# A change to a kernel

A Trainium2 kernel in raw Bass. Each change is traced through the code before it is run; then its result is given, and at the end why.

## The inputs

From the reference program:

~~~python
D_MODEL = 1024
BATCH = 1
SEQ = 512
DEPTH = 1
D_CONV = D_MODEL // 2
CONV_WIDTH = 31
M_INNER = D_MODEL // 2
M_HEADS = 4
M_HEAD_DIM = M_INNER // M_HEADS
QK_CONV_WIDTH = 4
CHUNK = 64
N_GROUPS = 4
E_PER_GROUP = 8
N_EXPERTS = N_GROUPS * E_PER_GROUP
TOP_K = 2
D_EXPERT = D_MODEL // 2
EXPERT_ROWS = 128
RMS_EPS = 1e-6
LN_EPS = 1e-5
IN_WIDTHS = (D_CONV, D_CONV, M_INNER, M_INNER, M_INNER, M_INNER, M_HEADS, M_HEADS, D_MODEL, D_MODEL)
D_IN = 2 * D_CONV + 4 * M_INNER + 2 * M_HEADS + 2 * D_MODEL
DEPTH_2 = 2
N_A_LAYERS = DEPTH_2 // 2
N_B_LAYERS = DEPTH_2 - N_A_LAYERS
A_HEADS = 8
A_DK = 128
A_DV = 128
A_CONV = 4
A_CHUNK = 64
A_QK = A_HEADS * A_DK
A_V = A_HEADS * A_DV
A_IN = 2 * A_QK + 2 * A_V + 2 * A_HEADS
B_HEADS = 16
B_KV_HEADS = 4
B_GROUP = B_HEADS // B_KV_HEADS
B_DH = 64
B_WINDOW = 128
B_BLOCK = 128
FFN_DIM = 2816
FFN_CONV = 3
EPS = 1e-6
_drawn_inputs = setup_inputs
def setup_inputs(seed=0):
    out = dict(first_inputs(seed))
    for name, value in second_inputs(seed + 1).items():
        if name != "x":
            out[name + "_2"] = value
    return out
def setup_inputs(seed=0):
    import zlib
    import numpy as np
    out = dict(_drawn_inputs(seed))
    spreads = {}
    factors = {'g_norm1': 6.671,
     'conv_dw_b': 5.256,
     'conv_ln_g': 8.0,
     'conv_ln_b': 6.669,
     'qk_conv_b': 7.338,
     'm_norm_g': 8.0,
     'g_norm2': 3.239,
     'b_rg': 8.0,
     'b_re': 8.0,
     'kv_norm_2': 3.631,
     'kv_b_2': 3.668,
     'b_norm_2': 6.147,
     'b_b_q_2': 8.0,
     'b_b_o_2': 9.834,
     'f_conv_b_2': 2.992,
     'b_sinks_2': 7.7}
    for name, (base, spread) in spreads.items():
        noise = np.random.default_rng([zlib.crc32(name.encode()), seed]).standard_normal(out[name].shape)
        drawn = base * np.exp(spread * noise) if base else spread * noise
        out[name] = __import__('jax').numpy.asarray(drawn.astype(out[name].dtype))
    for name, factor in factors.items():
        out[name] = (out[name] * factor).astype(out[name].dtype)
    return out
~~~

## The kernel

This version passes the check below. Parts that the changes do not touch are left out, as marked.

~~~python
from contextlib import ExitStack
import numpy as np
import concourse.bass as bass
from concourse import mybir
ALU = mybir.AluOpType
ACT = mybir.ActivationFunctionType
AX = mybir.AxisListType.X
F32 = mybir.dt.float32
F32R = mybir.dt.float32r
I32 = mybir.dt.int32
P = 128
D = 1024
# ... lines 13 to 55 left out
CONSTS = [("ident", P), ("ones", P), ("after", P), ("tri_strict", P), ("tri_incl", P),
# ... lines 57 to 105 left out
def build(nc, xt_in, wada, wall, wexp, w_if, w_router, w_ab, vecs, rows, b_if, cst_in, ints, att_bias, out_t):
# ... lines 107 to 110 left out
    with ctx:
        def sb(name, shape, dt=F32):
            return ctx.enter_context(nc.sbuf_tensor(name, shape, dt))
# ... lines 114 to 118 left out
        PS = ctx.enter_context(nc.psum_tensor("PS", [P, 8, 512], F32))
# ... lines 120 to 154 left out
        ident, ones = C("ident"), C("ones")
# ... lines 156 to 164 left out
        both = sb("both", [P, NG + E])
# ... lines 166 to 185 left out
        rs = [carve(NT) for _ in range(14)]
        r4 = [carve(NT, NG) for _ in range(3)]
        r8 = [carve(NT, EPG) for _ in range(5)]
        asg = [carve(NT, E) for _ in range(6)]
        onehot = [carve(NT, PAIR_ROWS) for _ in range(FIXED)]
        key = [carve(NT, 2) for _ in range(FIXED)]
# ... lines 192 to 194 left out
        er = [carve(E) for _ in range(10)]
# ... lines 196 to 199 left out
        posi = sb("posi", [P, 2, NT], I32)
# ... lines 201 to 327 left out
        def _(sp):
# ... lines 329 to 400 left out
                rwait(sp, S("m_pc"), done + m_done(-2, 1))
                gates(0, first)
                rwait(sp, S("m_pc"), done + m_done(-2, 3))
                up_second(before[1])
                up_first(0, first[0])
                rwait(sp, S("m_pc"), done + m_done(-2, 5))
                downs(before)
                rwait(sp, S("m_pc"), done + m_done(-1, 1))
                gates(1, second)
                rwait(sp, S("m_pc"), done + m_done(-1, 3))
                up_second(first[1])
                rwait(sp, S("m_pc"), done + m_done(-1, 5))
                downs(first)
                up_first(1, second[0])
            with sp.Fori(AHEAD, n) as d:
                done = 2 * PRODUCTS * d
                before, first, second = experts(2 * d - 1), experts(2 * d), experts(2 * d + 1)
                rwait(sp, S("m_pc"), done + m_done(-2, 3))
                up_second(before[1])
                rwait(sp, S("m_pc"), done + m_done(-2, 5))
                downs(before)
                gates(0, first)
                up_first(0, first[0])
                rwait(sp, S("m_pc"), done + m_done(-1, 3))
                up_second(first[1])
                rwait(sp, S("m_pc"), done + m_done(-1, 5))
                downs(first)
                gates(1, second)
                up_first(1, second[0])
            last = experts(2 * m + 1)
            rwait(sp, S("m_pc"), 2 * PRODUCTS * m + m_done(0, 3))
            up_second(last[1])
            rwait(sp, S("m_pc"), 2 * PRODUCTS * m + m_done(0, 5))
            downs(last)
            rwait(sp, S("m_sg"), 8 * n)
            for q in range(2):
                rwait(sp, S(f"xg{q}"), rows_in_at(None, n))
            sp.dma_start(wab[:], w_ab).then_inc(S("small2"), 16)
            for u in range(NU1, NU1 + 2):
                sp.dma_start(ring[:, u % 2], wall[u]).then_inc(S(f"unit{u % 2}"), 16)
            rwait(sp, S("sc0"), 32 * n + 16 * NT)
            sp.wait_ge(S("sc1"), 16 * (RESTS + NT))
            rwait(sp, S("m_pc"), 2 * PRODUCTS * n)
            for t in range(NT):
                sp.dma_start(A[:, 4 * t:4 * t + 4, :], y_asg.rearrange("(t p c) d -> t p (c d)", p=P, c=2)[t]).then_inc(S(f"to_A{t}"), 16)
            def load(u):
                if UNITS[u] in ("a_in7", "a_out0"):
                    sp.wait_ge(S("mm"), UNIT_USED[UNITS[u - 1]])
                    slot = 0
                else:
                    sp.wait_ge(S("mm"), UNIT_USED[UNITS[u - 2]])
                    slot = u % 2
                sp.dma_start(ring[:, slot], wall[u]).then_inc(S(f"unit{u % 2}"), 16)
            def load_up(layer):
                u0 = UIDX[f"up{layer}_0"]
                load(u0)
                load(u0 + 1)
                with sp.Fori(0, (FU - 3) // 2) as i:
                    for j in range(2):
                        sp.wait_ge(S("mm"), 8 * i + UNIT_USED[UNITS[u0 + j]])
                        sp.dma_start(ring[:, (u0 + j) % 2], wall[bass.ds(2 * i + u0 + 2 + j, 1)].rearrange("a p k n -> p (a k) n")).then_inc(S(f"unit{(u0 + j) % 2}"), 16)
                load(u0 + FU - 1)
            for u in range(NU1 + 2, UIDX["up0_0"]):
                if u == UIDX["a_out1"]:
                    sp.wait_ge(S("d_sm"), 2 * (NT - 1))
                load(u)
            load_up(0)
            for u in range(UIDX["down0_0"], UIDX["w_q1"] + 1):
                load(u)
            sp.wait_ge(S("xt"), 40)
            sp.dma_start(A[:, 12:20, :], att_bias.rearrange("p a b -> p (a b)").rearrange("p (a b) -> p a b", b=512)).then_inc(S("bias"), 16)
            for u in range(UIDX["w_q1"] + 1, UIDX["up1_0"]):
                load(u)
            load_up(1)
            for u in range(UIDX["down1_0"], NU):
                load(u)
            for q in range(NT):
                sp.wait_ge(S("h"), KD + q + 1)
                sp.dma_start(out_t[q], out_rows[:, q]).then_inc(S("out"), 16)
            sp.wait_ge(S("out"), 16 * NT)
# ... lines 481 to 486 stand in the diff
                freed(pe, g - 2)
                w = ring[:, unit_slot(name)]
                for j in range(4):
                    for k in range(k_tiles):
                        last = mm(PS[:, 4 * (g % 2) + j, :], w[:, k0 + k, j * P:(j + 1) * P], rhs(k), start=k == 0, stop=k == k_tiles - 1)
                    last.then_inc(S("mm"), 1)
            def wait_h(n):
                pe.wait_ge(S("h"), KD * (n + 1))
            def norm(n, bank):
                for k in range(KD):
                    pe.wait_ge(S("sq"), sq_count(n) + k + 1)
                    mm(PS[:, bank, :], ones, sq[:, k % 2, :], start=k == 0, stop=k == KD - 1).then_inc(S("sq_used"), 1)
            def norm_quarters(n):
                for k in range(KD):
                    g = QUARTER * (k % 4)
                    pe.wait_ge(S("sq"), sq_count(n) + k + 1)
                    last = mm(PS[g:g + QUARTER, NORM_BANK[n], :], ones[:, 0:QUARTER], A[:, k, :], start=k < 4, stop=k >= 4)
                last.then_inc(S("sq_used"), 1)
            def norm_total(n):
                pe.wait_ge(S("sq"), sq_count(n + 1))
                mm(PS[:, NORM_BANK[n], :], ones, sq[:, 0, :], start=True, stop=True).then_inc(S("sq_used"), 1)
            pe.wait_ge(S("small"), 32)
            norm(0, 0)
            def ada_rows(a):
                pe.wait_ge(S(ada_sem(a)), 16 * (1 if a < 4 else a // 2))
                w = ada_place(a)
                if 2 <= a < 6:
                    pe.wait_ge(S("ada_ev"), a - 1)
                for k in range(KD):
                    g = QUARTER * (k % 4)
                    last = mm(PS[g:g + QUARTER, ada_bank(a), :], sil_rows[:, k, :], w[:, k, :], start=k < 4, stop=k >= 4)
                last.then_inc(S("ada_row"), 1)
            def ada_cols(a, bank):
                if a < 6:
                    pe.wait_ge(S("ada_ev"), a + 1)
                else:
                    pe.wait_ge(S("ada_used"), a - 5)
                for j in range(4):
                    last = mm(PS[:, bank, 4 * a + j:4 * a + j + 1], ada_sums(a)[:, j * P:(j + 1) * P], ones[:, 0:1], start=True, stop=True)
                last.then_inc(S("ada_sum"), 1)
# ... lines 527 to 533 stand in the diff
                return mm(out, w[1], x_[0], start=False, stop=last_)
            def wait_split(n):
                pe.wait_ge(S("h_lo"), KD * (n + 1 + (MIX_SETS if n else 0)))
            for k in range(KD):
                pe.wait_ge(S("h_lo"), k + 1)
                last = product(PS[0:64, 4, :], (wif_hi[:, k, :], wif_lo[:, k, :]), (x_r[:, k, :], h_r[:, k, :]), k == 0, k == KD - 1)
            last.then_inc(S("if_mm"), 1)
            ada_rows(4)
            def v_rows():
                pe.wait_ge(S("ev_act"), 36)
                for t in range(NT):
                    for hd in range(MH):
                        last = nc.tensor.transpose(PS[:, t, hd * P:(hd + 1) * P], A[:, 16 + hd, t * P:(t + 1) * P], ident)
                last.then_inc(S("gT_mm"), 1)
            def conv_mean():
                pe.wait_ge(S("ev_act"), 38)
                pe.wait_ge(S("cv"), CT)
                for i in range(CT):
                    last = mm(PS[:, 0, :], ones, A[:, 40 + i, :], start=i == 0, stop=i == CT - 1)
                last.then_inc(S("cl_mm"), 1)
            def conv_var():
                for i in range(CT):
                    pe.wait_ge(S("cl_sq"), i + 1)
                    last = mm(PS[:, 3, :], ones, A[:, 4 + i, :], start=i == 0, stop=i == CT - 1)
                last.then_inc(S("cl_mm"), 1)
            def gate_columns():
                pe.wait_ge(S("g_rows"), 1)
                for t in range(NT):
                    last = nc.tensor.transpose(PS[:, 2, 256 + 4 * t:260 + 4 * t], gr[5][:, t * P:(t + 1) * P], ident[0:4, 0:4])
                last.then_inc(S("gT_mm"), 1)
            for g in range(10):
                if g == 1:
                    pe.wait_ge(S("if_ev"), 2)
                freed(pe, g - 2)
                for j in range(4):
                    p = 4 * g + j
                    if (g, j) in MOD_AT:
                        pe.wait_ge(S("mod_ev"), 2 + MOD_AT.index((g, j)))
                    pe.wait_ge(S("w_lo"), p + 1)
                    for k in range(KD):
                        last = product(PS[:, 4 * (g % 2) + j, :], (in_hi(p)[:, k, :], ring_r[:, g % 2, k, j * P:(j + 1) * P]),
                                       (x_r[:, k, :], h_r[:, k, :]), k == 0, k == KD - 1)
                    last.then_inc(S("mm"), 1)
                    if j < 2 and g in (0, 2, 4, 8):
                        n = (0, 2, 4, 8).index(g)
                        ada_cols(4 + 2 * n + j, MOD_BANK[n])
                    if p == 0:
                        ada_rows(5)
                    if p == 36:
                        v_rows()
                    if p == 37:
                        conv_mean()
                        gate_columns()
                    if p == 38:
                        conv_var()
            pe.wait_ge(S("g_rows"), 2)
            pe.wait_ge(S("em"), 3)
            pe.wait_ge(S("gT_ev"), 1)
            def head_maxima(hd):
                mm(PS[:, 4, :], max_of[:, hd * P:(hd + 1) * P], max_rows, start=True, stop=True).then_inc(S("ml_s"), 1)
            def head_scores(hd):
                pe.wait_ge(S("qk"), 2 * hd + 2)
                for s in range(NT):
                    mm(score_place(s), A[:, 48 + hd, s * P:(s + 1) * P], A[:, 44 + hd, s * P:T], start=True, stop=True).then_inc(S("ml_s"), 1)
            pe.wait_ge(S("ev_act"), 39)
            head_maxima(0)
            head_scores(0)
            pe.wait_ge(S("ev_act"), 41)
            for hd in range(MH):
                if hd == 1:
                    pe.wait_ge(S("cl_ev"), 1)
                if hd >= 2:
                    pe.wait_ge(S("ml_ad"), hd - 1)
                for s in range(NT):
                    pe.wait_ge(S("ml_p"), NT * hd + s + 1)
                    if s == NT - 1 and hd + 1 < MH:
                        head_maxima(hd + 1)
                    mm(PS[:, num_bank(hd), s * P:T], A[:, 16 + s, hd * P:(hd + 1) * P], A[:, 52 + s, s * P:T], start=s == 0,
                       stop=s == NT - 1)
                    last = mm(PS[:, 7, s * P:T], sums_of[:, hd * P:(hd + 1) * P], A[:, 52 + s, s * P:T], start=not hd and not s,
# ... lines 614 to 616 left out
                    head_scores(hd + 1)
            mm(PS[:, 5, :], group_of, gr[7], start=True, stop=True).then_inc(S("ml_n"), 1)
            def inverse_rows():
                pe.wait_ge(S("ml_h"), 1)
                for hd in range(MH):
                    mm(PS[:, 4 + hd, :], inverse_of[:, hd * P:(hd + 1) * P], inverse_hi, start=True, stop=False)
                    mm(PS[:, 4 + hd, :], inverse_of[:, hd * P:(hd + 1) * P], inverse_lo, start=False, stop=True).then_inc(S("ml_n"), 1)
            def head_means():
                for hd in range(MH):
                    pe.wait_ge(S("ml_h"), 1 + hd + 1)
                    mm(PS[:, 4 + hd, :], ones, A[:, 8 + hd, :], start=True, stop=True).then_inc(S("ml_mu"), 1)
            def head_vars():
                for hd in range(MH):
                    pe.wait_ge(S("ml_sq"), hd + 1)
                    mm(PS[:, 4 + hd, :], ones, A[:, 12 + hd, :], start=True, stop=True).then_inc(S("ml_var"), 1)
            def out_tile_of(q, u_hi, u_lo):
                slot, ks, cols = out_piece(q)
                pe.wait_ge(S("w_lo"), PIECES_IN + q + 1)
                w_lo = ring_r[:, slot, ks, cols]
                for k in range(CT):
                    last = product(PS[:, mix_bank(q), :], (out_hi(q)[:, k, :], w_lo[:, k, :]), (u_hi(k), u_lo(k)), k == 0, k == CT - 1)
                last.then_inc(S("mm"), 1)
            pe.wait_ge(S("h_lo"), KD + CT)
            for q in range(8):
                if q == 2:
                    inverse_rows()
                    head_means()
                if q == 3:
                    head_vars()
                if q >= 4:
                    pe.wait_ge(S("ev_dve"), q - 3)
                out_tile_of(q, lambda k: h_r[:, k, :], lambda k: h_hi_r[:, 2 + k, :])
            pe.wait_ge(S("ml_std"), MH)
            pe.wait_ge(S("h_lo"), 2 * KD)
            for q in range(8, 16):
                if q >= 12:
                    pe.wait_ge(S("ev_dve"), q - 7)
                out_tile_of(q, lambda k: hid_r[:, 16 + k, :], lambda k: hid_r[:, 8 + k, :])
            def router_logits(ks):
                for k in ks:
                    pe.wait_ge(S("xt"), k + 1)
                    last = mm(PS[HALF * (k % 2):HALF * (k % 2 + 1), 4, :], wg[:, k, :], x[:, k, :], start=k < 2, stop=k >= KD - 2)
                return last
            def square_sums(ks):
                for k in ks:
                    g = QUARTER * (k % 4)
                    pe.wait_ge(S("sq"), sq_count(1) + k + 1)
                    last = mm(PS[g:g + QUARTER, 5, :], ones[:, 0:QUARTER], x2[k], start=k < 4, stop=k >= 4)
                return last
            for p in range(KD):
                if p == KD - 1:
                    pe.wait_ge(S("wg"), 5)
                    pe.wait_ge(S("xt"), KD - 2)
                    mm(PS[:, 7, 0:NG + E], ones, wshift[:, 0, 0:NG + E], start=True, stop=True).then_inc(S("logits"), 1)
                    router_logits(range(KD - 2))
                    square_sums(range(4))
                pe.wait_ge(S("ev_dve"), p + 9)
                pe.wait_ge(S("w_lo"), PIECES_IN + 16 + p + 1)
                for k in range(KD):
                    if p == 0:
                        pe.wait_ge(S("h_lo"), 2 * KD + k + 1)
                    last = product(PS[:, mix_bank(16 + p), :], (in_hi(p)[:, k, :], ring_r[:, unit_slot(f"w_out{p // 4}"), k, (p % 4) * P:(p % 4 + 1) * P]),
                                   (merged_hi(k), a_r(24 + k)[:, 0, :]), k == 0, k == KD - 1)
                last.then_inc(S("mm"), 1)
            router_logits(range(KD - 2, KD)).then_inc(S("logits"), 1)
            square_sums(range(4, KD)).then_inc(S("logits"), 1)
            pe.wait_ge(S("eps"), 8)
            pe.wait_ge(S("rexp"), 1)
            for t in range(NT):
                last = mm(PS[:, 6, 64 * t:64 * t + NG + E], lgT[:, t * P:(t + 1) * P], both[:], start=True, stop=True)
            last.then_inc(S("logits"), 1)
            pe.wait_ge(S("rg"), 1)
            for t in range(NT):
                last = mm(PS[:, 7, 64 + t:65 + t], sums_q[:, t * P:(t + 1) * P], ones[:, 0:1], start=True, stop=True)
            last.then_inc(S("logits"), 1)
            def tokens_T(t):
                if t >= 2:
                    pe.wait_ge(S("ht_ev"), t - 1)
                for k in range(KD):
                    last = nc.tensor.transpose(PS[:, 2 * (t % 2) + k // 4, (k % 4) * P:(k % 4 + 1) * P], x[:, k, t * P:(t + 1) * P], ident)
# ... lines 697 to 706 stand in the diff
                    for lo, n, e, bank in ((0, HALF, 0, 5), (HALF, HALF, 1, 5), (P, QUARTER, 0, 4)):
                        v = 4 * (NT * f + t) + 2 * e
                        last = mm(PS[lo % P:lo % P + n, bank + 2 * f, 0:2], onehot[f][:, t, lo:lo + n], C("mine")[:, v:v + 2], start=t == 0, stop=t == NT - 1)
                last.then_inc(S("rank"), 1)
            pe.wait_ge(S("ht_ev"), NT)
            def rows_T(q, count, rest):
                pe.wait_ge(S(f"xg{q}"), count)
                for k in range(KD):
                    last = nc.tensor.transpose(PS[:, k // 4, (k % 4) * P:(k % 4 + 1) * P], xg[q][0][:, k // 4, (k % 4) * P:(k % 4 + 1) * P], ident)
                last.then_inc(S("m_tr"), 1 if rest else 2)
                if not rest:
                    return
                for k in range(KD):
                    last = nc.tensor.transpose(PS[:, 2, k * QUARTER:(k + 1) * QUARTER], xg[q][1][:, k // 4, (k % 4) * P:(k % 4 + 1) * P], ident[QUARTER * q:QUARTER * (q + 1), QUARTER * q:QUARTER * (q + 1)])
                last.then_inc(S("m_tr"), 1)
            def main_of(bank, w, steps):
                for k in range(KD):
                    for j in range(2):
                        last = mm(PS[HALF * j:HALF * (j + 1), bank, :], x_main[:, k // 4, (k % 4) * P + HALF * j:(k % 4) * P + HALF * (j + 1)],
                                  w[j][:, k, :], start=k == 0, stop=k == KD - 1)
                last.then_inc(S("m_pc"), steps)
            def rest_of(w):
                for k in range(KD):
                    for half in range(2):
                        g = HALF * (k % 2) + QUARTER * half
                        last = mm(PS[g:g + QUARTER, 5, 0:256], x_rest[:, k * QUARTER:(k + 1) * QUARTER], w[0][:, k, 256 * half:256 * (half + 1)],
                                  start=k < 2, stop=k >= KD - 2)
                last.then_inc(S("m_pc"), 1)
            def gate_and_up(d, q, rest):
                steps = 1 if rest else 2
                pe.wait_ge(S(f"wg{q}"), 32 * d + 32)
                pe.wait_ge(S("m_x"), 4 * d + (2 * q + 1))
                main_of(3, moe_gate[q], steps)
                if rest:
                    pe.wait_ge(S("m_x"), 4 * d + (2 * q + 2))
                    pe.wait_ge(S("m_y1"), 2 * d + (q + 1))
                    rest_of(moe_gate[q])
                pe.wait_ge(S(f"wu0{q}"), 16 * d + 16)
                pe.wait_ge(S("wu1"), 32 * d + 16 * (q + 1))
                main_of(4, moe_up[q], steps)
                if rest:
                    pe.wait_ge(S("m_h"), 8 * d + (4 * q + 1))
                    rest_of(moe_up[q])
                pe.wait_ge(S("m_h"), 8 * d + (4 * q + 2))
                for k in range(4):
                    last = nc.tensor.transpose(PS[:, 3, k * P:(k + 1) * P], hid_main[:, k * P:(k + 1) * P], ident)
                last.then_inc(S("m_tr"), 1 if rest else 2)
            def rest_T(d, q):
                pe.wait_ge(S("m_h"), 8 * d + (4 * q + 4))
                for k in range(2):
                    last = nc.tensor.transpose(PS[:, 4, k * HALF:(k + 1) * HALF], hid_rest[:, k * P:(k + 1) * P], ident[0:HALF, 0:HALF])
                last.then_inc(S("m_tr"), 1)
            def down(d, q, rest):
                pe.wait_ge(S("m_ht"), 2 * d + (q + 1))
                pe.wait_ge(S("m_y0"), 2 * d + (q + 1))
                for j in range(2):
                    pe.wait_ge(S(f"wd{j}"), 32 * d + 16 * (q + 1))
                for half in range(2):
                    for k in range(4):
                        for j in range(2):
                            last = mm(PS[HALF * j:HALF * (j + 1), 6 + half, :], hT_main[:, k * P + HALF * j:k * P + HALF * (j + 1)],
                                      moe_dn[j][:, 4 * half + k, :], start=k == 0, stop=k == 3)
                last.then_inc(S("m_pc"), 1 if rest else 2)
                if not rest:
                    return
                pe.wait_ge(S("m_hr"), 2 * d + (q + 1))
                for k in range(4):
                    at = HALF * (k % 2) + QUARTER * (k // 2)
                    for t in range(4):
# ... lines 776 to 782 stand in the diff
                rows_T(1 - q, rows_in_at(p + 1), p + 1 < RESTS)
                rest_T(d, q)
                down(d, q, True)
            n = doubles(pe)
            with pe.Fori(RESTS // 2, n) as d:
                for q in range(2):
# ... lines 789 to 794 stand in the diff
                    last = nc.tensor.transpose(PS[:, k, t * P:(t + 1) * P], A[:, 16 + 2 * t + k // 4, (k % 4) * P:(k % 4 + 1) * P], ident)
                    if t == NT - 1:
                        last.then_inc(S("yT"), 1)
            def w_split(slot, k, cols):
                return w_hi_r[:, k, cols], ring_r[:, slot, k, cols]
            def h_split(k):
                return h_hi_r[:, k, :], h_r[:, k, :]
            def hb_split(k):
                return hb_hi_r[:, k, :], top_r[:, k, :]
            def sgroup(g, rhs, frees=False, sums=None, emptied=None):
                name = GROUPS[g][0][0]
                freed(pe, g - 2)
                for j in range(4):
                    pe.wait_ge(S("w_lo"), split_count(UIDX[name], j))
                    if g == G_WQ and j == 3:
                        pe.wait_ge(S("rT"), 1)
                    if emptied is not None:
                        pe.wait_ge(S("l_ev"), emptied + j + 1)
                    for k in range(KD):
                        last = product(PS[:, 4 * (g % 2) + j, :], w_split(unit_slot(name), k, slice(j * P, (j + 1) * P)), rhs(k), k == 0, k == KD - 1)
                        if frees and j == 3 and k < KD - 1:
                            last.then_inc(S("h_free"), 1)
                    last.then_inc(S("mm"), 1)
                    if sums is not None:
                        pe.wait_ge(S("ev_dve"), EMPTIED[g - 1][1] - 4 + j + 1)
                        pe.wait_ge(S("l_sq"), sums + j + 1)
                        mm(PS[:, 4 * ((g + 1) % 2) + j, :], ones, sq[:, (sums + j) % 2, :], start=True, stop=True).then_inc(S("l_mm"), 1)
            def first_tile(g, split, n):
                name = GROUPS[g][0][0]
                freed(pe, g - 2)
                pe.wait_ge(S("w_lo"), split_count(UIDX[name], 0))
                for k in range(KD):
                    pe.wait_ge(S("h_lo"), KD * (split + MIX_SETS) + k + 1)
                    last = product(PS[:, 4 * (g % 2), :], w_split(unit_slot(name), k, slice(0, P)), h_split(k), k == 0, k == KD - 1)
                last.then_inc(S("mm"), 1)
                freed(pe, g - 1)
                norm_quarters(n)
                other_tiles(g, range(1, 2))
                norm_total(n)
            def some_tiles(g, rhs, tiles):
                name = GROUPS[g][0][0]
                for j in tiles:
                    pe.wait_ge(S("w_lo"), split_count(UIDX[name], j))
                    if g == G_WQ and j == 3:
                        pe.wait_ge(S("rT"), 1)
                    for k in range(KD):
                        last = product(PS[:, 4 * (g % 2) + j, :], w_split(unit_slot(name), k, slice(j * P, (j + 1) * P)), rhs(k), k == 0, k == KD - 1)
                    last.then_inc(S("mm"), 1)
            def other_tiles(g, tiles):
                name = GROUPS[g][0][0]
                for j in tiles:
                    pe.wait_ge(S("w_lo"), split_count(UIDX[name], j))
                    for k in range(KD):
                        last = product(PS[:, 4 * (g % 2) + j, :], w_split(unit_slot(name), k, slice(j * P, (j + 1) * P)), h_split(k), k == 0, k == KD - 1)
                    last.then_inc(S("mm"), 1)
            def a_tile(m, ks=range(KD)):
                pe.wait_ge(S("w_lo"), split_count(NU1 + m // 4, m % 4))
                for k in ks:
                    last = product(PS[:, m, :], w_split(unit_slot(UNITS[NU1 + m // 4]), k, slice((m % 4) * P, (m % 4 + 1) * P)), h_split(k), k == 0, k == KD - 1)
                if ks[-1] == KD - 1:
                    last.then_inc(S("mm"), 1)
            FIRST_KS, LAST_KS = range(KD // 2), range(KD // 2, KD)
            for k in range(KD):
                if k == 5:
                    norm_quarters(2)
                if k == 6:
                    norm_total(2)
                pe.wait_ge(S("h_lo"), KD * (1 + MIX_SETS) + k + 1)
                for m in range(min(k + 1, 4)):
                    if k == m:
                        pe.wait_ge(S("w_lo"), split_count(NU1, m))
                    for kk in range(0 if k == m else k, k + 1):
                        last = product(PS[:, m, :], w_split(unit_slot(UNITS[NU1]), kk, slice(m * P, (m + 1) * P)), h_split(kk), kk == 0, kk == KD - 1)
                    if k == KD - 1:
                        last.then_inc(S("mm"), 1)
            def gate_rows(ks):
                for k in ks:
                    last = product(PS[0:2 * DH, 4, :], (wab_hi[:, k, :], wab_lo[:, k, :]), h_split(k), k == 0, k == KD - 1)
                return last
            gate_rows(FIRST_KS)
# ... lines 875 to 881 left out
            for t in range(NT):
                last = nc.tensor.transpose(PS[:, 7, 16 * t:16 * t + 16], ab_rows[:, t * P:(t + 1) * P], ident[0:2 * DH, 0:2 * DH])
# ... lines 884 to 898 left out
            for t in range(NT):
# ... lines 900 to 903 left out
                for hd in range(DH):
                    last = nc.tensor.transpose(PS[:, 4 + 2 * (t % 2) + hd // 4, (hd % 4) * P:(hd % 4 + 1) * P], A[:, 46 + hd, t * P:(t + 1) * P], ident)
# ... lines 906 to 914 left out
            for t in range(NT):
# ... lines 916 to 920 left out
                for hd in range(DH):
                    last = nc.tensor.transpose(PS[:, 2 * (t % 2) + hd // 4, (hd % 4) * P:(hd % 4 + 1) * P], A[:, 8 + hd, t * P:(t + 1) * P], ident)
# ... lines 923 to 981 left out
            def o_transposed(c):
                pe.wait_ge(S("o"), 2 * c + 1)
                for hd in range(DH):
                    last = nc.tensor.transpose(PS[:, 2 * (c % 2) + hd // 4, (hd % 4) * P:(hd % 4 + 1) * P], o_tok[:, hd, :], ident)
# ... lines 986 to 1041 left out
            def ffn(layer, g_up, g_dn, split, n):
# ... lines 1043 to 1056 left out
                for m in range(2):
                    g = g_dn + m
                    freed(pe, g - 2)
                    for ui in range(3):
                        u = UIDX[f"down{layer}_{3 * m + ui}"]
# ... lines 1062 to 1083 left out
            for t in range(NT):
                last = mm(PS[:, 3, t:t + 1], rstd[0:1, t * P:(t + 1) * P], ones[0:1, 0:1], start=True, stop=True)
# ... lines 1086 to 1098 left out
            def weights_T(u):
# ... lines 1100 to 1102 left out
                for i in range(4):
                    for kk in range(0 if u // KVH else 1, 2):
                        n = 2 * i + kk
                        last = nc.tensor.transpose(PS[:, 4 + n // 4, (n % 4) * P:(n % 4 + 1) * P], A[:, p_at(u) + n // 4, (n % 4) * P:(n % 4 + 1) * P], ident)
# ... lines 1107 to 1118 left out
            def rows_out(u):
                pe.wait_ge(S("at_on"), u + 1)
                for i in range(2):
                    last = nc.tensor.transpose(PS[:, 6 + u % 2, 256 + i * P:256 + (i + 1) * P], o_rows(u)[:, i * P:(i + 1) * P], ident)
# ... lines 1123 to 1159 left out
            for q in range(NT):
                mm(PS[:, 4 + q, 0:P], ones, squares[:, 0, q * P:(q + 1) * P], start=True, stop=False)
            for q in range(NT):
                pe.wait_ge(S("sq"), sq_count(7) + KD - 1 + q + 1)
                mm(PS[:, 4 + q, 0:P], ones, squares[:, KD - 1, q * P:(q + 1) * P], start=False, stop=True).then_inc(S("sq_used"), 1)
        @block.scalar
        def _(act):
# ... lines 1167 to 1254 left out
                    act.wait_ge(S("mm"), out_tile(q - 4))
# ... lines 1256 to 1386 left out
                    act.wait_ge(S("mm"), tile_done(u - 1, j) if free_count is None else free_count)
# ... lines 1388 to 1565 left out
            def ffn(layer, g_up):
# ... lines 1567 to 1589 left out
                act.wait_ge(S("mm"), UNIT_USED[f"up{layer}_{FU - 1}"])
                hidden(range(13, FT))
                for u in range(5):
                    for j in range(4):
                        w_hi(UIDX[f"down{layer}_{u}"] + 1, j)
# ... lines 1595 to 1664 left out
        def _(dve):
# ... lines 1666 to 1737 left out
            any_rows = ident[0:SPLIT_ROWS].rearrange("p (a b) -> p a b", a=1).broadcast_to([SPLIT_ROWS, MH, P])
            link(tt(max_rows.rearrange("p (a b) -> p a b", b=P), any_rows, any_rows, ALU.subtract))
            tt(max_of.rearrange("p (a b) -> p a b", b=P), ident[0:SPLIT_ROWS, 0:4].rearrange("p (a b) -> p a b", b=1).broadcast_to([SPLIT_ROWS, MH, P]),
               ident[0:SPLIT_ROWS, 32:36].rearrange("p (a b) -> p a b", b=1).broadcast_to([SPLIT_ROWS, MH, P]), ALU.add)
# ... lines 1742 to 1786 left out
            cp(group_of.rearrange("p (a b) -> p a b", b=QUARTER), ident[0:4, 0:4].rearrange("p (a b) -> p a b", b=1).broadcast_to([4, MH, QUARTER])).then_inc(S("em"), 1)
# ... lines 1788 to 1827 left out
            cp(inverse_of.rearrange("p (a b) -> p a b", b=P), ident.rearrange("p (a b) -> p a b", b=QUARTER)[:, :, 0:1].broadcast_to([P, MH, P]))
# ... lines 1829 to 1846 left out
                dve.wait_ge(S("mm"), out_tile(q))
# ... lines 1848 to 1914 left out
            tt(both[:], ident[:, 0:NG + E], ident[:, HALF:HALF + NG + E], ALU.add).then_inc(S("eps"), 1)
# ... lines 1916 to 2254 left out
            def ffn(layer, g_up, g_dn):
# ... lines 2256 to 2295 left out
                for m in range(2):
                    u = UIDX[f"down{layer}_{3 * m}"]
# ... lines 2298 to 2410 left out
        def _(pool):
# ... lines 2412 to 2498 left out
def pack(I):
# ... lines 2500 to 2502 left out
    def put(name, *slabs):
        o = 0
        for s in slabs:
            wall[UIDX[name], :, o:o + s.shape[1]] = s
            o += s.shape[1]
# ... lines 2508 to 2522 left out
    for l in range(2):
        up, dn = g["f_w_up_2"][l], g["f_w_down_2"][l]
        for i in range(FU):
            u = np.concatenate([slab(up, 0, 8, 256 * i, 256), slab(up, 0, 8, FF + 256 * i, 256)], 2)
            put(f"up{l}_{i}", u)
        for m in range(2):
            for i in range(3):
                put(f"down{l}_{3 * m + i}", slab(dn, 8 * i, 8 if i < 2 else FT - 16, 512 * m))
# ... lines 2531 to 2547 left out
    vecs = np.concatenate([feat(np.ascontiguousarray(src[n])) for n, _ in VECS], 1)
    assert vecs.shape == (P, NVEC)
# ... lines 2550 to 2555 left out
    cst = np.concatenate([np.eye(P), np.ones((P, P)), np.where(f < p, NEG, 0.0), (p < f) * 1.0, (p <= f) * 1.0,
# ... lines 2557 to 2568 left out
def kernel(**inputs):
# ... lines 2570 to 2573 left out
    handles = {name: nc.dram_tensor(name, list(v.shape), mybir.dt.from_np(v.dtype), kind="ExternalInput").ap() for name, v in arrays.items()}
# ... lines 2575 to 2578 left out
~~~

## The check

Each version is built for the chip and then run in the instruction-level simulator with its race detector on. The run must end, and the outputs must be finite and agree with the reference within bounds. A version can fail by a data race, a semaphore race, a deadlock, NaN or inf, wrong values, a read of memory that it has not written, or a refusal by the build. The simulator fills memory that was never written with NaN and refuses most reads of bytes that still belong to an earlier tile.

## Change 1, to the kernel above

~~~diff
--- before.py
+++ after.py
@@ -481,6 +481,9 @@
         @block.tensor
         def _(pe):
             mm = nc.tensor.matmul
+            def spare(out, n):
+                for _ in range(n):
+                    mm(out, ident[:, 0:out.shape[0]], ones, start=True, stop=True)
             def group(g, k_tiles, rhs, k0=0):
                 name = GROUPS[g][0][0]
                 unit_here(pe, name)
@@ -527,7 +530,9 @@
             pe.wait_ge(S("eps"), 7)
             for a in range(4):
                 ada_rows(a)
+                spare(PS[:, 4, 0:P], 2)
                 ada_cols(a, 1)
+            spare(PS[:, 4, 0:P], 10)
             def product(out, w, x_, first, last_):
                 mm(out, w[0], x_[0], start=first, stop=False)
                 mm(out, w[0], x_[1], start=False, stop=False)
@@ -697,10 +702,12 @@
                 last.then_inc(S("ht_mm"), 1)
             for t in range(NT):
                 tokens_T(t)
+            spare(PS[:, 4, 256:256 + P], 8)
             pe.wait_ge(S("asg"), 1)
             every = asg[2].rearrange("p a b -> p (a b)")
             mm(PS[:, 7, 0:NT * E], ones, every, start=True, stop=True)
             mm(PS[:, 6, 0:NT * E], C("tri_strict"), every, start=True, stop=True).then_inc(S("rank"), 1)
+            spare(PS[:, 4, 256:256 + P], 10)
             for f in range(FIXED):
                 pe.wait_ge(S("rg"), 4 + f)
                 for t in range(NT):
@@ -776,7 +783,9 @@
                         last = mm(PS[QUARTER * t:QUARTER * (t + 1), 5, 256:512], hT_rest[:, at:at + QUARTER],
                                   moe_dn[0][:, 4 * (t // 2) + k, 256 * (t % 2):256 * (t % 2 + 1)], start=k == 0, stop=k == 3)
                 last.then_inc(S("m_pc"), 1)
+            spare(PS[:, 3, 0:P], 13)
             rows_T(0, 32, True)
+            spare(PS[:, 3, 0:P], 7)
             for p in range(RESTS):
                 d, q = p // 2, p % 2
                 gate_and_up(d, q, True)
@@ -789,6 +798,7 @@
                     gate_and_up(d, q, False)
                     rows_T(1 - q, rows_in_at(2 * d + (q + 1), d + q), False)
                     down(d, q, False)
+            spare(PS[:, 2, 0:P], 44)
             for t in range(NT):
                 pe.wait_ge(S("y_sum"), t + 1)
                 for k in range(KD):
~~~

### Trace

1. Hunks in order.
 - H1 defines `spare(out, n)`: n matmuls of `ident[:, 0:out.shape[0]]` by `ones`, start and stop true, no wait, no increment.
 - H2 puts 2 spares per trip of the first ada loop and 10 after it, in bank 4, columns 0:128.
 - H3 puts 8 spares after `tokens_T` and 10 after the counting matmuls, in bank 4, columns 256:384.
 - H4 puts 13 and 7 spares in bank 3, columns 0:128, around `rows_T(0, 32, True)`.
 - H5 puts 44 spares in bank 2, columns 0:128, before the y transposes.

2. Operands. `PS[:, 4, 0:P]` is [128,128] fp32, so the stationary slice is `ident[:, 0:128]`, and `ones` is the 128-column constant already used as a stationary operand. Moving width 128 equals output width 128, 512 bytes, inside one bank. Both constants are in SBUF. `pe.wait_ge(S("small"), 32)` and `norm(0, 0)` already read `ones`; `ada_cols` reads it too. Does `ident` come with it? It is carved by the same `C(...)` out of the constant input, so the same load should cover it. The load line is left out.

3. H2: does any live data sit in bank 4 during the ada loop? `norm(0, 0)` is bank 0 and `ada_cols(a, 1)` is bank 1. `ada_bank` is left out, but the printed order narrows it. `product(PS[0:64, 4, :] ...)` is followed at once by `ada_rows(4)`, and `ada_rows(5)` runs at p == 0, both before `if g == 1: pe.wait_ge(S("if_ev"), 2)`. Each ada row writes all 512 columns on every quarter, so bank 4 for a = 4 or 5 would destroy the gate rows. The wait `S("ada_ev"), a - 1` at a = 2, 3, 4, 5 asks for rows a - 2 to be evacuated, which fits two alternating banks. So rows 0 to 3 likely stay out of bank 4. This is an inference from the waits.

4. After the 10 spares, `product` begins bank 4 with start true at k = 0. The bits of the quadrants it writes are cleared and the data overwritten. Matmuls complete in program order, so the reader behind `if_mm` sees only gate rows. No accumulation group is open in bank 4 across a spare: the bank 1 columns are single start/stop matmuls, and the ada row group closes before them.

5. H3: is the router sum in bank 4 still being read? `router_logits` writes it and `lgT` is made from it (`both` adds its two halves). The PE reads `lgT` only after `eps` 8 and `rexp` 1, so the copy out of bank 4 precedes that read, and the spares come later still. `tokens_T(t)` uses banks 0 to 3. The counts stand in banks 6 and 7. The spares touch neither.

6. The 10 later spares precede the `onehot` groups. For f = 0 these use banks 5 and 4; for f = 1, banks 7 and 6. Bank 4's group starts at t = 0 with start true, after the last spare, and runs to t = 3 with no spare inside. Is a Vector or Scalar access of bank 4 possible meanwhile? No printed line makes one; those engines' bodies are left out.

7. H4: bank 3 was last written by `tokens_T(3)` (banks 2, 3). `pe.wait_ge(S("ht_ev"), NT)` stands before the spares. `tokens_T(2)` reuses both banks 0 and 1 after `ht_ev` 1, so each count covers both banks of its t, and 4 covers bank 3. Between the spares, `rows_T` writes banks 0, 1, 2. The next bank 3 user, `main_of(3, ...)`, starts at k = 0 with start true on the same queue; its reader waits for `m_pc`.

8. H5: bank 2 is last written by `rows_T(..., True)` at p = RESTS - 2, since the rest flag is `p + 1 < RESTS`. At p = RESTS - 1 the PE waits `m_x`, 4d + 2q + 2, before `rest_of` reads `x_rest`, so the copy out of bank 2 is complete. The Fori body with rest False writes banks 0, 1, 3, 4, 6, 7 only. Afterwards the y transposes overwrite all four slices of bank 2, each 128 columns, and `yT` counts only them. Nothing live is lost.

9. Semaphores: spares neither wait nor increment, so every count stays and no cycle can appear. They only delay `mm`, `rank` and `m_tr` increments. Outputs of spares are finite and unread.

10. Weighing: no fault was met. The riskiest new access is the bank 4 write in the ada loop, closed by `ada_rows(4)` and `ada_rows(5)` coexisting with `PS[0:64, 4, :]`; next is bank 3, closed by `pe.wait_ge(S("ht_ev"), NT)`. Unseen bank accesses on other engines leave some doubt. The forecast is a pass.

Verdict before the run: it passes the check (chance of passing: 88 in 100).

### Result

The version passed the check. It also gave the right result on a Trainium2 chip.

## Why change 1 passed

A near version failed with a data race:

~~~text
PsumBankConflict: PSUM bank conflict (core 0): PE WRITE(PS) and the earlier DVE READ(PS) both use PSUM bank 4, partitions 0-31, and nothing orders them: the earlier instruction is DVE instruction #475 and engine PE is only synchronized with DVE instructions through #473.
Prior Instruction I-11747 : DVE TensorTensor out=[dt.int32@idx_set+2:[[8, 32], [1, 2]]] in=[dt.float32@PS_set+2048:[[4096, 32], [1, 2]], dt.float32@cst_set+828:[[862, 32], [1, 2]]] op=AluOpType.add  update:S[posi]++1
[cut]
~~~

From that version to this one:

~~~diff
--- before.py
+++ after.py
@@ -784,7 +784,7 @@
                                   moe_dn[0][:, 4 * (t // 2) + k, 256 * (t % 2):256 * (t % 2 + 1)], start=k == 0, stop=k == 3)
                 last.then_inc(S("m_pc"), 1)
-            spare(PS[:, 4, 256:256 + P], 13)
+            spare(PS[:, 3, 0:P], 13)
             rows_T(0, 32, True)
-            spare(PS[:, 4, 256:256 + P], 7)
+            spare(PS[:, 3, 0:P], 7)
             for p in range(RESTS):
                 d, q = p // 2, p % 2
~~~

The place most easily broken is the 13 spare matmuls before `rows_T(0, 32, True)`. They have no wait of their own, and the rank groups have just run.

For f = 0 the `onehot` matmuls write `PS[lo % P:lo % P + n, bank + 2 * f, 0:2]` with bank 4, 32 partitions. The message shows the Vector engine reading it: `PS_set+2048` is 4 × 512, so bank 4, partitions 0-31, added to `cst_set+828`, with `update:S[posi]++1`. That is Vector instruction #475, while the PE is synchronized only through #473. The near version's spares wrote bank 4, columns 256 to 383. The columns differ from 0:2, but the rule, from the message and the PSUM page, goes by bank and quadrant.

This version writes bank 3. Its last earlier writer is `tokens_T(3)`, and `pe.wait_ge(S("ht_ev"), NT)` before `rows_T` is defined covers its evacuation. The next bank 3 user, `main_of(3, ...)`, opens with `start=k == 0` on the same queue.

The message does not print which PE write met the read; likely it is one of the 13. The 7 come after the wait on `xg0` inside `rows_T`. In the passing kernel that wait likely also protects the later bank 4 write, `main_of(4, ...)`, because the gather needs `posi`; the gather's lines are left out.

The trace in hindsight. Step 7 decided it: bank 3, `tokens_T(3)` and `ht_ev` at NT. Step 6 placed the f = 0 `onehot` group in bank 4 but did not carry it forward as the hazard, and step 10 ranked the ada loop's bank 4 above bank 3; the near run shows how exposed the place before `rows_T` is.

Step 9 is false: "They only delay `mm`, `rank` and `m_tr` increments". The spares also stand ahead of `ada_sum`, `if_mm`, `m_pc` and `yT` increments on the PE queue.

Step 3 inferred `ada_bank`, step 2 the load of `ident`, and steps 5 and 6 rested on engine bodies that are left out. The pass settles those doubts for the simulator, and the chip run gave the right result.

To carry over. When unwaited filler matmuls are added, list the last access, read or write, of each other engine to the whole PSUM bank and quadrant, not only to the columns, and find a PE wait ahead of the filler that covers each of them, or move the filler to a bank where there is one.
